# A change to a kernel

A Trainium2 kernel in Tile. Each change is traced through the code before it is run; then its result is given, and at the end why.

## The inputs

From the reference program:

~~~python
D_MODEL = 1024
BATCH = 1
SEQ = 256
DEPTH = 2
CHUNK = 64
Q_BLOCK = 128
NORM_EPS = 1e-6
POOL_WIDTH = D_MODEL // 4
POOL_GROUPS = 4
POOL_GROUP_DIM = POOL_WIDTH // POOL_GROUPS
POOL_WINDOWS = (2, 4, 8, 16)
CONV_WIDTH = D_MODEL // 4
CONV_K = 3
SGU_WIDTH = D_MODEL // 4
SGU_GROUPS = 4
SGU_GROUP_DIM = SGU_WIDTH // SGU_GROUPS
SGU_SEG = 128
DIFF_HEADS = 4
DIFF_QK_DIM = 64
DIFF_V_DIM = 2 * DIFF_QK_DIM
ATTN_WIDTH = DIFF_HEADS * DIFF_V_DIM
REL_BUCKETS = 32
REL_MAX_DIST = 128
N_SOFTMAX_MAPS = 2 * DIFF_HEADS
N_BRANCH = 4
D_FF = 2816
N_EXPERTS = 8
TOP_K = 2
D_FF_EXPERT = 3584
N_DENSE = (DEPTH + 1) // 2
N_MOE = DEPTH // 2
OFF_POOL = 0
OFF_CONV = OFF_POOL + POOL_WIDTH
OFF_SGU = OFF_CONV + 3 * CONV_WIDTH
OFF_ATTN = OFF_SGU + 2 * SGU_WIDTH
OFF_GATE = OFF_ATTN + 3 * ATTN_WIDTH
IN_COLS = OFF_GATE + N_BRANCH * D_MODEL
N_MEM = 256
GROUP_WIDTH = 512
D_MIX = 4 * GROUP_WIDTH
RET_HEADS = 4
RET_HEAD_DIM = 128
RET_CHUNK = 128
ROPE_BASE = 10000.0
SSD_HEADS = 8
def setup_inputs(seed=0):
    out = dict(first_inputs(seed))
    for name, value in second_inputs(seed + 1).items():
        if name != "x":
            out[name + "_2"] = value
    return out
def setup_inputs(seed=0):
    import zlib
    import numpy as np
    out = dict(_drawn_inputs(seed))
    spreads = {}
    factors = {'sgu_ln_g': 3.755,
     'k_norm_g': 2.695,
     'post_norm_g_2': 3.976,
     'conv_b_2': 3.446,
     'd_skip_2': 8.0,
     'ssd_norm_g_2': 5.257,
     'mem_norm_g_2': 8.0}
    for name, (base, spread) in spreads.items():
        noise = np.random.default_rng([zlib.crc32(name.encode()), seed]).standard_normal(out[name].shape)
        drawn = base * np.exp(spread * noise) if base else spread * noise
        out[name] = jnp.asarray(drawn.astype(out[name].dtype))
    for name, factor in factors.items():
        out[name] = (out[name] * factor).astype(out[name].dtype)
    return out
~~~

## The kernel

This version passes the check below. Parts that the changes do not touch are left out, as marked.

~~~python
import math
from contextlib import ExitStack
import numpy as np
import concourse.bass as bass
import concourse.tile as tile
from concourse import mybir
F32 = mybir.dt.float32
F32R = mybir.dt.float32r
I32 = mybir.dt.int32
U32 = mybir.dt.uint32
AF = mybir.ActivationFunctionType
ALU = mybir.AluOpType
AX = mybir.AxisListType
PSUM = bass.MemoryType.PSUM
EPS = 1e-6
D = 1024
FF = 2816
FE = 3584
NE = 8
NEG = -1e30
MAGIC = 1597463007 + (1 << 30) - (1 << 22)
COLS = {}
def _cols_plan():
    n = 0
    def add(name, w):
        nonlocal n
        COLS[name] = n
        n += w
# ... lines 29 to 45 left out
NCOLS = _cols_plan()
ROWS = {"dl_0": 0, "dl_1": 256}
# ... lines 48 to 50 left out
NROWS = 560
C_ID, C_TRIU, C_TRIL, C_ONES, C_STRICT, C_MASK, C_NEG, C_IOTA = 0, 128, 256, 384, 512, 640, 1024, 1408
NCST = 1536
C_SEL = 1536
# ... lines 55 to 97 left out
def _rg(a, n):
    return [(a, a + n)]
# ... lines 100 to 104 left out
    def put(key, *spec, later=False):
        plan[key] = len(order)
        order.append(spec)
        stages.append(stage)
        if not later:
            use.append(plan[key])
# ... lines 111 to 118 left out
        def gates(b):
            for i in range(4):
                put(("a", l, "g", b, i), "w_in", (l,), 0, 8, _rg(3072 + b * 1024 + 256 * i, 256))
        def branch(b):
            nm = ("w_branch_pool", "w_branch_conv", "w_branch_sgu", "w_branch_attn")[b]
            if b < 3:
                put(("a", l, "b", b, 0), nm, (l,), 0, 2, _rg(0, 1024))
            else:
                for i in range(2):
                    put(("a", l, "b", b, i), nm, (l,), 0, 4, _rg(512 * i, 512))
# ... lines 129 to 138 left out
    def memkv(l, *parts):
        for p in parts:
            put(("b", l, "mkv", p), "w_mem_kv_2", (l,), 0, 8, _rg(256 * p, 256))
    def layer_b(l):
        def p(nm, i, c0):
            put(("b", l, nm, i), "w_in_2", (l,), 0, 8, _rg(c0 + 256 * i, 256))
# ... lines 145 to 187 left out
LATE = 3
W_OUT_ORDER = (2, 3, 4, 5, 0, 1, 6, 7)
PLAN, ORDER, STAGES, USE = weight_plan()
NT = len(ORDER)
BANKS = {"ps": 2, "ac": 4, "tr": 2}
def _size(ap):
    n = 1
    for d in ap.shape[1:]:
        n *= d
    return n
class Clock:
    def __init__(self):
        self.at = dict.fromkeys(("PE", "ACT", "DVE", "POOL", "DMA"), 0.0)
        self.ready, self.last, self.rings = {}, {}, {}
    def op(self, eng, cost, outs, ins, after=0.0, lag=0.1):
        t = max([self.at[eng], after] + [self.ready.get(x, 0.0) + (lag if self.ready.get(x + "/e") != eng else 0.0)
                                         for x in ins + outs])
        self.at[eng] = t + cost
        for x in outs:
            self.ready[x] = t + cost
            self.ready[x + "/e"] = eng
        for x in ins + outs:
            self.last[x] = max(self.last.get(x, 0.0), t + cost)
    def when(self, needs):
        t = 0.0
        for a in needs:
            if isinstance(a, str):
                r = self.rings.get(a[:2], [])
                back = BANKS[a[:2]] + 1 - int(a[2:] or 1)
                t = max(t, self.last.get(r[-back], 0.0) if len(r) >= back else 0.0)
            else:
                t = max(t, self.ready.get(a.tensor.name, 0.0))
        return t
    def ring(self, key, bufs, ap):
        r = self.rings.setdefault(key, [])
        if len(r) >= bufs:
            self.ready[ap.tensor.name] = self.last.get(r[-bufs], 0.0)
        r.append(ap.tensor.name)
TABLES = {AF.Exp: 0, AF.Tanh: 0, AF.Gelu: 1, AF.Silu: 2, AF.Ln: 3}
def aps_func(args, kw):
    return next((a for a in args if isinstance(a, AF)), kw.get("func"))
class Engine:
    def __init__(self, real, name, clock):
        self.real, self.name, self.clock, self.table = real, name, clock, None
    def __getattr__(self, what):
        f = getattr(self.real, what)
        def call(*args, **kw):
# ... lines 235 to 244 left out
            if self.name == "PE":
                n = _size(out)
                c = 0.107 if what == "transpose" else n * (0.000417 if ins[0].dtype == F32R else 0.00167)
            elif self.name == "ACT":
                c = 0.09 + n * 0.00083
                fn = aps_func(args, kw)
                if fn in TABLES and TABLES[fn] != self.table:
                    self.table = TABLES[fn]
                    c += 1.28
            elif self.name == "DVE":
                c = 0.07 + n * (0.00062 if what in ("tensor_scalar", "tensor_copy", "memset") else 0.00104)
            else:
# ... lines 257 to 265 left out
class Prog:
    NW, NH, NM, HEAP = 4, 3, 2, 37
    SPARE = 1, 4, 4
    def __init__(self, tc, io, only=None):
# ... lines 270 to 272 left out
        self.V, self.S, self.G, self.T = (Engine(e, n, self.clock) for e, n in (
            (nc.vector, "DVE"), (nc.scalar, "ACT"), (nc.gpsimd, "POOL"), (nc.tensor, "PE")))
        self.seq = [i for i in USE if only is None or STAGES[i] in only]
        self.used = self.prepped = self.loaded = 0
        self.no_load = self.no_prep = self.only_ring = len(self.seq)
        self.raw, self.ready = {}, {}
        self.out = {"w": 0, "m": 0, "h": 0}
# ... lines 280 to 282 left out
    def h(self, dt=F32, name="h"):
        if self.ring is not None:
            t = self.ring[name].pop(0)
            self.ring[name].append(t)
            return t
        return self.hp.tile([128, 512], dt, tag="h", name=name)
    def sm(self, n, name="sm", dt=F32):
        return self.sp.tile([128, 32], dt, tag="s", name=name)[:, :n]
    def psb(self, tag):
        bufs = BANKS[tag]
        t = self.pp.tile([128, 512], F32, tag=tag, name=tag, bufs=bufs)
        self.clock.ring(tag, bufs, t)
        return t
    def col(self, name, j=0, n=1):
        c = COLS[name] + j
        return self.cols[:, c:c + n]
    def row(self, name, n):
        c = ROWS[name]
        return self.rows[:, c:c + n]
    def rsqrt(self, src, n, scale):
        V = self.V
        v, y, t = self.sm(n), self.sm(n), self.sm(n)
        V.tensor_scalar(v, src, -0.5 * scale, -0.5 * EPS, op0=ALU.mult, op1=ALU.add)
        yi = y.bitcast(I32)
        V.tensor_scalar(yi, v.bitcast(I32), 1, None, op0=ALU.logical_shift_right)
        V.tensor_scalar(yi, yi, -1, MAGIC, op0=ALU.mult, op1=ALU.add)
        for _ in range(3):
            if n < 3:
                for i in range(n):
                    c = slice(i, i + 1)
                    V.scalar_tensor_tensor(t[:, c], y[:, c], v[:, c], y[:, c], op0=ALU.mult, op1=ALU.mult)
            else:
# ... lines 315 to 318 left out
    def split(self, src, scale=None):
        H, L = self.h(F32R, "sH"), self.h(F32R, "sL")
        self.split_to(H, L, src, scale)
        return H, L
    def split_to(self, H, L, src, scale=None):
        if scale is None:
            self.S.activation(H, src, AF.Copy)
            self.V.tensor_tensor(L, src, H.bitcast(F32), op=ALU.subtract)
        else:
            self.S.activation(H, src, AF.Copy, scale=scale)
            self.V.scalar_tensor_tensor(L, src, scale, H.bitcast(F32), op0=ALU.mult, op1=ALU.subtract)
    SLACK = 3.5
    def task(self, g):
        self.tasks.append([g, None])
    def step(self, t):
        try:
            t[1] = next(t[0])
        except StopIteration:
            self.tasks.remove(t)
            return True
        return t[1] is not False
    def tick(self):
        c = self.clock
        going = True
        while going:
            going = False
            for t in list(self.tasks):
                pe = c.at["PE"]
                if max(c.at["DVE"], c.at["ACT"]) > pe + self.SLACK:
                    return
                if t[1] is not False and c.when(t[1] or ()) > pe + 0.1:
                    continue
                if self.step(t):
                    going = True
                    break
    def until(self, cond):
        while not cond():
            for t in sorted(self.tasks, key=lambda t: self.clock.when(t[1] or ())):
                if self.step(t):
                    break
            else:
                raise AssertionError("no step left")
    def finish(self):
        self.until(lambda: not self.tasks)
    def load(self, src, kind="w", parts=1):
        if kind == "h":
            w = [self.h(F32, "wraw") for _ in range(4)]
        elif kind == "m":
            w = [self.pm.tile([128, 2048], F32, tag="m", name="wm", bufs=self.NM)]
# ... lines 368 to 377 left out
    def raw_tile(self):
        w = self.wp.tile([128, 2048], F32, tag="w", name="w", bufs=self.NW)
        self.clock.ring("w", self.NW, w)
        return w
    def pair(self):
        H = self.wp.tile([128, 2048], F32R, tag="wh", name="wh", bufs=self.NH)
        L = self.wp.tile([128, 2048], F32R, tag="wl", name="wl", bufs=self.NH)
        self.clock.ring("wh", self.NH, H)
        self.clock.ring("wl", self.NH, L)
        return H, L
    def prep(self, w, HL):
        for _ in self.prep_steps(w, HL):
            pass
        return HL
    def prep_steps(self, w, HL):
        H, L = HL
        n = 2048 // len(w)
        for i, a in enumerate(w):
            sl = slice(i * n, i * n + n)
            self.S.activation(H[:, sl], a, AF.Copy)
            self.V.tensor_tensor(L[:, sl], a, H[:, sl].bitcast(F32), op=ALU.subtract)
            yield
    def room(self):
        if self.out["w"] < self.NW:
            return "w"
        if self.loaded >= self.only_ring:
            return None
        if self.pm is not None and self.out["m"] < self.NM:
            return "m"
        if self.out["h"] < self.spare:
            return "h"
    def loads(self):
        while self.loaded < self.no_load:
            kind = self.room()
            if kind is None:
                return
            self.raw[self.loaded] = kind, self.load(self.io["wts"][self.seq[self.loaded]], kind,
                                                    parts=1 if self.loaded else 4)
            self.out[kind] += 1
            self.loaded += 1
    def ahead(self, n=None):
        end = min(self.used + (self.depth if n is None else n), self.no_prep)
        self.loads()
        while self.prepped < end:
            kind, w = self.raw.pop(self.prepped)
            self.ready[self.prepped] = self.prep(w, self.pair())
            self.prepped += 1
            self.out[kind] -= 1
            del w
            self.loads()
    def next_steps(self):
        if self.prepped > self.used + 1 or self.prepped >= self.no_prep:
            return
        self.loads()
        kind, w = self.raw.pop(self.prepped)
        HL = self.ready[self.prepped] = self.pair()
        self.prepped += 1
        if len(w) == 1:
            w = [w[0][:, i:i + 512] for i in range(0, 2048, 512)]
        yield from self.prep_steps(w, HL)
        self.out[kind] -= 1
    def W(self, key, early=False):
        assert self.seq[self.used] == PLAN[key], (key, self.seq[self.used])
        if early or self.used not in self.ready:
            self.ahead(self.NH)
        self.used += 1
        return self.ready.pop(self.used - 1)
    def mm_w(self, out, W, X, nk, ncols, c0, k0=0, start=True, stop=True):
        H, L = W
        mm = self.T.matmul
        XH, XL = X
        for k in range(nk):
            a = k * ncols + c0
            mm(out, lhsT=H[:, a:a + 128], rhs=XH[k0 + k], start=start and k == 0, stop=False)
            mm(out, lhsT=H[:, a:a + 128], rhs=XL[k0 + k], start=False, stop=False)
            mm(out, lhsT=L[:, a:a + 128], rhs=XH[k0 + k], start=False, stop=stop and k == nk - 1)
    def mm_t(self, outs, W, X, nk, ncols, t, k0=0, start=True, stop=True, c0=0):
        H, L = W
        mm = self.T.matmul
        XH, XL = X
        n = min(512, ncols // len(outs))
        ts = slice(t * 128, t * 128 + 128)
        for k in range(nk):
            for xs, ws, first, last in ((XH, H, True, False), (XH, L, False, False), (XL, H, False, True)):
                for i, o in enumerate(outs):
                    a = k * ncols + c0 + i * n
                    mm(o, lhsT=xs[k0 + k][:, ts], rhs=ws[:, a:a + n],
                       start=start and k == 0 and first, stop=stop and k == nk - 1 and last)
    def four(self):
        return [[self.psb("ac") for _ in range(2)] for _ in range(2)]
    def add(self, acc, key, X, k0=0, start=False):
        W = self.W(key)
        for t in range(2):
            self.mm_t(acc[t], W, X, 2, 1024, t, k0=k0, start=start, stop=False)
            if t == 0:
                self.ahead()
            self.tick()
    def tail(self, acc, steps):
        held = []
        n = len(steps)
        for i, (key, X, k0) in enumerate(steps):
            held.append(self.W(key))
            self.ahead(n - 1 - i)
            self.mm_t(acc[0], held[i], X, 2, 1024, 0, k0=k0, start=False, stop=i == n - 1)
            self.tick()
        yield 0, acc[0]
        for i, (key, X, k0) in enumerate(steps):
            if i < n - 1:
                self.mm_t(acc[1], held[i], X, 2, 1024, 1, k0=k0, start=False, stop=False)
                self.ahead(self.NH - n + i + 1)
                self.tick()
            else:
# ... lines 490 to 493 left out
    def proj_w(self, key, X):
        W = self.W(key)
        ps = self.psb("ps")
        for j in range(2):
            self.mm_w(ps[:, j * 256:j * 256 + 256], W, X, 8, 256, j * 128)
            if j == 0:
                self.ahead()
                self.tick()
        return ps
    def proj_t(self, key, X):
        W = self.W(key)
        ps = self.psb("ps")
        for t in range(2):
            self.mm_t([ps[:, t * 256:t * 256 + 256]], W, X, 8, 256, t)
            if t == 0:
                self.ahead()
                self.tick()
        return ps
    def keep(self, ps, name):
        o = self.h(F32, name)
        self.S.activation(o, ps, AF.Copy)
        return o
    def transposed(self, blocks, tag="tr"):
        ps = self.psb(tag)
        for j, b in enumerate(blocks):
            self.T.transpose(ps[:, j * 128:j * 128 + 128], b, self.ident)
        return ps
    def norm_rows(self, x, rows):
        V, S = self.V, self.S
        ss, s1 = self.sm(4), self.sm(2)
        xr = [self.xrp.tile([128, D], F32, tag="xr", name="xr") for _ in range(2)]
        both = isinstance(rows, tuple)
        for t, acc in rows:
            for i in range(2):
                sl = slice(i * 512, i * 512 + 512)
                if acc is not None:
                    V.tensor_tensor(x[t][:, sl], x[t][:, sl], acc[i], op=ALU.add)
                S.activation(xr[t][:, sl], x[t][:, sl], AF.Square, accum_out=ss[:, 2 * t + i:2 * t + i + 1])
            if both:
                continue
            V.tensor_tensor(s1[:, t:t + 1], ss[:, 2 * t:2 * t + 1], ss[:, 2 * t + 1:2 * t + 2], op=ALU.add)
            r = self.rsqrt(s1[:, t:t + 1], 1, 1.0 / D)
            V.tensor_scalar(xr[t], x[t], r, None, op0=ALU.mult)
        if both:
            V.tensor_tensor(s1, ss[:, 0:4:2], ss[:, 1:4:2], op=ALU.add)
            r = self.rsqrt(s1, 2, 1.0 / D)
            for t in range(2):
                V.tensor_scalar(xr[t], x[t], r[:, t:t + 1], None, op0=ALU.mult)
        return xr
    def norm_T(self, x, g, rows, filler=None):
        xr = self.norm_rows(x, rows)
        if filler:
            self.depth = 1
            filler()
            self.depth = self.NH - 1
        beside = self.next_steps()
        X = [], []
        for _ in self.finish_T(lambda t, k: xr[t][:, k * 128:k * 128 + 128], g, X,
                                ("tr", "tr", "ac", "ac")):
            next(beside, None)
        for _ in beside:
            pass
        self.ahead(2)
        return X
    def finish_T(self, block, g, X, tags=("tr",) * 4):
        turned = [None] * 4
        def turn(kp):
            turned[kp] = self.transposed([block(t, 2 * kp + kk) for kk in range(2) for t in range(2)], tags[kp])
        for kp in range(4):
            if tags[3] != "tr" and kp == 0:
                for i in range(4):
                    turn(i)
            elif tags[3] == "tr":
                turn(kp)
            ps = turned[kp]
            H, L = self.h(F32R, "xH"), self.h(F32R, "xL")
            for kk in range(2):
                sl = slice(kk * 256, kk * 256 + 256)
                self.split_to(H[:, sl], L[:, sl], ps[:, sl], scale=g[:, 2 * kp + kk:2 * kp + kk + 1])
                X[0].append(H[:, sl])
                X[1].append(L[:, sl])
            yield "tr",
    def setup(self, es):
        tc, nc, io = self.tc, self.nc, self.io
        cp = es.enter_context(tc.tile_pool(name="const", bufs=1))
        self.wp = es.enter_context(tc.tile_pool(name="wts", bufs=3))
        self.sp = es.enter_context(tc.tile_pool(name="small", bufs=56))
        self.xrp = es.enter_context(tc.tile_pool(name="xr", bufs=2))
        self.pp = es.enter_context(tc.tile_pool(name="psum", bufs=2, space=PSUM))
        self.hp = es.enter_context(tc.tile_pool(name="heap", bufs=self.HEAP))
        self.x = [cp.tile([128, D], F32, name=f"x{t}") for t in range(2)]
        self.cst = cp.tile([128, NCST], F32, name="cst")
        self.cols = cp.tile([128, NCOLS], F32, name="cols")
        self.rows = cp.tile([128, NROWS], F32, name="rows")
        for t in range(2):
            nc.sync.dma_start(self.x[t], io["x"][t * 128:t * 128 + 128, :])
        nc.sync.dma_start(self.cst[:, 0:512], io["cst"][:, 0:512])
        nc.sync.dma_start(self.cols, io["cols"])
        self.loads()
        nc.sync.dma_start(self.cst[:, 512:NCST], io["cst"][:, 512:NCST])
        nc.sync.dma_start(self.rows, bass.AP(tensor=io["rows"].tensor, offset=io["rows"].offset,
                                             ap=[[0, 128], [1, NROWS]]))
        self.rt = cp.tile([128, 32], F32, name="rt")
        self.rt2 = cp.tile([128, 32], F32, name="rt2")
        self.cnt = cp.tile([1, 1], I32, name="cnt")
        self.ident = self.cst[:, C_ID:C_ID + 128]
    def load_row(self, src, n):
        out = []
        for i in range(n):
            t = self.h(F32, "row")
            self.S.dma_start(t, bass.AP(tensor=src.tensor, offset=src.offset + i * 512,
                                                ap=[[0, 128], [1, 512]]))
            out.append(t)
        return out
    def bias_tiles(self):
        nc, io = self.nc, self.io
        self.rc = self.pa.tile([128, 512], F32, name="rc")
        ca = self.h(F32, "ca")
        rb = self.pa.tile([32, 8], F32, name="rb")
        self.B = self.pa.tile([128, 8, 256], F32, name="B")
        self.G.dma_start(ca, io["cst_a"][:, 512:1024])
# ... lines 615 to 617 left out
        ps = self.psb("tr")
# ... lines 619 to 621 left out
        scr = self.scr.tile([8, 384], F32, name="scr")
# ... lines 623 to 632 left out
            ps = self.psb("tr")
# ... lines 634 to 636 left out
    def lam(self, l):
        V, S = self.V, self.S
# ... lines 639 to 651 left out
    def sgu(self, l, vg, ug, wT, bc):
        V, T = self.V, self.T
# ... lines 654 to 662 left out
        ps = self.psb("ac")
# ... lines 664 to 670 left out
        for j in range(2):
            sl = slice(j * 256, j * 256 + 256)
            V.scalar_tensor_tensor(sg[:, sl], ps[:, sl], self.col(f"lng_{l}", j), bc[:, sl],
                                   op0=ALU.mult, op1=ALU.add)
# ... lines 675 to 677 left out
    def pool(self, l, pad, pw):
        V, T = self.V, self.T
        pa = self.padp.tile([128, 2, 272], F32, tag="pad", name="padb")
# ... lines 681 to 683 left out
        def tail(j, s, src):
            r = slice(64 * s, 64 * s + 64)
            V.tensor_tensor(pv[r, j], src[r, j, 16:272], rc[r, j], op=ALU.mult)
        V.tensor_tensor(pa[:, :, 1:272], pad[:, :, 1:272], pad[:, :, 0:271], op=ALU.add)
        tail(0, 0, pa)
        pb = self.padp.tile([128, 2, 272], F32, tag="pad", name="padc")
# ... lines 690 to 698 left out
        ps = self.psb("ac")
# ... lines 700 to 702 left out
        H, L = self.h(F32R, "ypH"), self.h(F32R, "ypL")
        for j in range(2):
            sl = slice(j * 256, j * 256 + 256)
            self.split_to(H[:, sl], L[:, sl], ps[:, sl], scale=self.col(f"psc_{l}", j))
        self.Y[0] = self.halves((H, L))
    def attn(self, l, qk, ss, v, nlam, subg):
        V, S, T = self.V, self.S, self.T
        rs = self.rsqrt(ss, 32, 1.0 / 64)
        qkT = [None] * 4
        def scaled(i):
            z = qk[i].rearrange("p (g d) -> p g d", d=64)
            V.tensor_tensor(z, z, rs[:, 8 * i:8 * i + 8, None].to_broadcast([128, 8, 64]), op=ALU.mult)
        def turned(i):
            ps = self.transposed([qk[i][:, t * 256 + hh * 128:t * 256 + hh * 128 + 128]
                                  for hh in range(2) for t in range(2)])
            qkT[i] = self.h(F32, "qkT")
            S.activation(qkT[i], ps, AF.Copy, scale=self.col(f"{'qk'[i // 2]}g_{l}"))
        def logits(m, heads, qs, n):
            ps = self.psb("ac")
            for a, hd in enumerate(heads):
                o = (hd % 2) * 256
                r = slice(64 * m, 64 * m + 64)
                T.matmul(ps[:, a * n:a * n + n], lhsT=qkT[hd // 2][r, o + qs:o + qs + 128],
                         rhs=qkT[2 + hd // 2][r, o:o + n], start=True, stop=True)
# ... lines 727 to 736 left out
        def combine(pa, pb, n, heads):
            (p0, s0), (p1, s1) = pa, pb
            V.reciprocal(s0, s0)
            V.reciprocal(s1, s1)
            V.tensor_scalar(s1, s1, nlam, None, op0=ALU.mult)
            for a in range(len(heads)):
                sl = slice(a * n, a * n + n)
                V.tensor_scalar(p0[:, sl], p0[:, sl], s0[:, a:a + 1], None, op0=ALU.mult)
                V.scalar_tensor_tensor(p0[:, sl], p1[:, sl], s1[:, a:a + 1], p0[:, sl], op0=ALU.mult, op1=ALU.add)
            return p0
        def a_T(i, a1):
            out = []
            for hh in range(2):
                hd = 2 * i + hh
                tr = self.transposed([a0[:, hd * 128:hd * 128 + 128], a1[:, hh * 256:hh * 256 + 128],
                                      a1[:, hh * 256 + 128:hh * 256 + 256]])
                aT = self.h(F32, "aT")
                S.activation(aT[:, 0:384], tr[:, 0:384], AF.Copy)
                out.append(aT)
            return out
        def values(i, aTs):
            po = self.psb("ac")
# ... lines 759 to 773 left out
        scaled(2)
        yield qk[0], qk[2], "tr2"
        turned(0)
        turned(2)
        scaled(1)
        scaled(3)
        yield qk[1], qk[3], "tr2"
        turned(1)
        turned(3)
        yield qkT + [self.B, "ac2"]
        A0 = [logits(m, (0, 1, 2, 3), 0, 128) for m in range(2)]
# ... lines 785 to 790 left out
        A1 = [logits(m, (2, 3), 128, 256) for m in range(2)]
        yield a0, a1, A1[0][0], A1[1][0], "tr2"
        aT = a_T(0, a1)
        a1 = combine(*A1, 256, (2, 3))
        yield aT + [a1, "ac", "tr2"]
        values(0, aT)
        aT = a_T(1, a1)
# ... lines 798 to 801 left out
        for i in range(2):
            ov = os[i].rearrange("p (g d) -> p g d", d=128)
            V.tensor_tensor(ov, ov, ro[:, 4 * i:4 * i + 4, None].to_broadcast([128, 4, 128]), op=ALU.mult)
        yield os + ["tr2"]
        y = [self.split(self.transposed([os[i][:, t * 256 + hh * 128:t * 256 + hh * 128 + 128]
                                         for hh in range(2) for t in range(2)]), scale=subg) for i in range(2)]
        self.Y[3] = self.halves(*y)
    @staticmethod
    def halves(*tiles):
        return tuple([t[n][:, j * 256:j * 256 + 256] for t in tiles for j in range(2)] for n in range(2))
    def layer_a(self, l, X, before_out=None, mixed=None):
# ... lines 813 to 817 left out
        pw = self.pa.tile([128, 256], F32, tag="pw", name="pw")
# ... lines 819 to 846 left out
        ps = self.proj_w(("a", l, "pa"), X)
        pad = self.padp.tile([128, 2, 272], F32, tag="pad", name="pada")
# ... lines 849 to 854 left out
        ps = self.proj_w(("a", l, "ch"), X)
        zc = self.padp.tile([128, 2, 272], F32, tag="pad", name="zc")
# ... lines 857 to 860 left out
        for j in range(2):
            sl = slice(j * 256, j * 256 + 256)
            S.activation(yc[:, sl], zc[:, j, 16:272], AF.Copy, scale=self.col(f"cw_{l}", 4 + j))
            for i in (1, 0):
                V.scalar_tensor_tensor(yc[:, sl], zc[:, j, 14 + i:270 + i], self.col(f"cw_{l}", 2 * i + j),
                                       yc[:, sl], op0=ALU.mult, op1=ALU.add)
        ps = self.proj_w(("a", l, "cb"), X)
        V.tensor_tensor(yc, yc, ps, op=ALU.mult)
# ... lines 869 to 872 left out
        def gates(b):
            for i in range(4):
                ps = self.proj_w(("a", l, "g", b, i), X)
                th[b, i] = self.h(F32, "th")
                S.activation(th[b, i], ps, AF.Tanh, scale=0.5)
                self.tick()
        def branch(b):
# ... lines 880 to 882 left out
            for i in range(4):
                if i * 256 % nc_ == 0:
                    W = self.W(("a", l, "b", b, i * 256 // nc_))
                ps = self.psb("ac" if i % 2 else "ps")
# ... lines 887 to 892 left out
                else:
                    G.tensor_tensor(mg[i], mg[i], t_, op=ALU.add)
                if b == 3 and i:
                    mg[i - 1] = self.split(mg[i - 1], scale=0.5)
                if i == 1 or nk == 4 and i == 3:
                    self.ahead()
            if b == 3:
                mg[3] = self.split(mg[3], scale=0.5)
            self.tick()
        gates(0)
# ... lines 903 to 915 left out
        M = self.halves(*mg)
# ... lines 917 to 920 left out
    def ffn(self, X):
        V, S = self.V, self.S
        acc = self.four()
        Y = {}
        for f in range(22):
# ... lines 926 to 931 left out
            V.tensor_tensor(g[:, 0:256], g[:, 0:256], ps[:, 256:512], op=ALU.mult)
            sl = slice(i * 256, i * 256 + 256)
            self.split_to(Y[j][0][:, sl], Y[j][1][:, sl], g[:, 0:256])
            self.tick()
            if i == 0 and 0 < j < 10:
                self.add(acc, ("f", "d", j - 1), self.halves(Y.pop(j - 1)), start=j == 1)
        self.finish()
        return self.tail(acc, [(("f", "d", j), self.halves(Y.pop(j)), 0) for j in (9, 10)])
    def moe(self, rows, fillers, late, close):
# ... lines 941 to 943 left out
        def per(a, n=8):
            return a.rearrange("p (t h) -> p t h", t=2)
# ... lines 946 to 951 left out
        xr = [self.xrp.tile([128, D], F32, tag="xr", name="xr") for _ in range(2)]
        for t, acc in rows:
            for i in range(2):
                sl = slice(i * 512, i * 512 + 512)
                if acc is not None:
                    V.tensor_tensor(self.x[t][:, sl], self.x[t][:, sl], acc[i], op=ALU.add)
# ... lines 958 to 960 left out
        hT = []
        for kp in range(4):
            ps = self.transposed([self.x[t][:, k * 128:k * 128 + 128] for k in (2 * kp, 2 * kp + 1)
                                  for t in range(2)])
            o = self.h(F32, "hT")
            if kp % 2:
                S.activation(o, ps, AF.Copy)
            else:
                V.tensor_copy(o, ps)
            hT.append(o)
        pl = self.psb("ac")
# ... lines 972 to 991 left out
        ps = self.psb("tr")
# ... lines 993 to 1002 left out
        for t in range(2):
            for i in range(2):
                sl = slice(i * 512, i * 512 + 512)
                V.scalar_tensor_tensor(xr[t][:, sl], self.x[t][:, sl], r[:, t:t + 1], grow[i],
                                       op0=ALU.mult, op1=ALU.mult)
# ... lines 1008 to 1013 left out
        def combine():
            V.tensor_scalar(w1, w2, 1.0, None, op0=ALU.add)
            V.reciprocal(w1, w1)
            V.tensor_tensor(w2, w2, w1, op=ALU.mult)
            for o, w in ((o1, w1), (o2, w2)):
                V.tensor_tensor(per(o), per(o), w[:, :, None].to_broadcast([128, 2, 8]), op=ALU.mult)
            V.tensor_tensor(comb, o1, o2, op=ALU.add)
        def gather(pcol, dst):
# ... lines 1022 to 1025 left out
            xs = [], []
            for kq in range(2):
                ps = self.psb("tr")
                for k in range(4):
                    c = (4 * kq + k) * 128
                    for t in range(2):
                        T.matmul(ps[:, k * 128:k * 128 + 128], lhsT=xr[t][:, c:c + 128],
# ... lines 1033 to 1036 left out
            ps = self.psb("tr")
# ... lines 1038 to 1042 left out
        def gate_up(ps, W, X, i):
            self.mm_t([ps], W, X, 4, 512, 0, k0=4 * i, start=i == 0, stop=i == 1)
        def act(ps):
            g = self.h(F32, "g")
            S.activation(g[:, 0:256], ps[:, 0:256], AF.Silu)
            V.tensor_tensor(g[:, 0:256], g[:, 0:256], ps[:, 256:512], op=ALU.mult)
            return g
        def turn(g):
            tr = self.psb("tr")
            for c in range(2):
                T.transpose(tr[:, c * 128:c * 128 + 128], g[:, c * 128:c * 128 + 128], self.ident)
            a = self.h(F32R, "a")
            self.split_to(a[:, 0:256], a[:, 256:512], tr[:, 0:256])
            return [a[:, 0:128], a[:, 128:256]], [a[:, 256:384], a[:, 384:512]]
        def scatter(y, st, ccol):
            ys = [self.split(b) for b in y]
            yield ys[0] + ys[1] + ("tr2", "ac2")
            for t in range(2):
                for i in range(2):
                    ps = self.psb("ac" if t else "tr")
                    for j in range(2):
                        T.matmul(ps, lhsT=st[:, t * 128:t * 128 + 128], rhs=ys[i][j], start=j == 0, stop=j == 1)
                    xs = self.x[t][:, i * 512:i * 512 + 512]
                    V.scalar_tensor_tensor(xs, ps, ccol[t], xs, op0=ALU.mult, op1=ALU.add)
        got = {e: [] for e in range(NE)}
        def prepare(e):
            return gather([posm[:, 8 * t + e:8 * t + e + 1] for t in range(2)], got[e])
        for _ in prepare(0):
# ... lines 1071 to 1075 left out
        for n in range(NE * 14 + 1):
# ... lines 1077 to 1080 left out
                ps = self.psb("ps")
                gate_up(ps, self.W(("m", e, u, 0), early=True), X, 0)
            if n:
                A = turn(g)
# ... lines 1085 to 1087 left out
            if n:
                e1, u1 = divmod(n - 1, 14)
                if u1 == 0:
                    y = [self.psb("ac") for _ in range(2)]
                self.mm_t(y, self.W(("m", e1, u1, 2), early=True), A, 2, 1024, 0, start=u1 == 0, stop=u1 == 13)
                if u1 == 13:
                    self.task(scatter(y, got[e1][0][1],
                                      [comb[:, 8 * t + e1:8 * t + e1 + 1] for t in range(2)]))
                    got.pop(e1)
                if u1 == 5 and e1 + 1 < NE:
                    self.task(prepare(e1 + 1))
                if u1 == LATE and e1 == NE - 1:
                    self.spare = 0
                    late()
# ... lines 1102 to 1113 left out
        with self.tc.If(most > 128):
# ... lines 1115 to 1118 left out
            with self.tc.For_i(0, NE, 1) as ev:
                def weights(u, i):
                    src = io["wts"][bass.ds(ev * 42 + (base + 3 * u + i), 1)]
                    w, HL = raws[0], pairs[0]
                    for z in (raws, pairs):
                        z.append(z.pop(0))
                    nc.sync.dma_start(w, src.rearrange("a p c -> (a p) c"))
                    return self.prep([w], HL)
                one = []
                for _ in gather([rp[:, 8 * t:8 * t + 1] for t in range(2)], one):
                    pass
                X, st = one[0]
                y = [self.psb("ac") for _ in range(2)]
                for u in range(14):
                    ps = self.psb("ps")
                    for i in range(2):
                        gate_up(ps, weights(u, i), X, i)
                    A = turn(act(ps))
# ... lines 1137 to 1144 left out
    def mem_norm(self, l):
# ... lines 1146 to 1160 left out
        for j in range(4):
            V.tensor_scalar(m[j], m[j], r[:, j // 2:j // 2 + 1], None, op0=ALU.mult)
        yield m + ["tr2"]
        X = [], []
        yield from self.finish_T(lambda t, k: m[2 * t + k // 4][:, (k % 4) * 128:(k % 4) * 128 + 128],
                                 self.col(f"mng_{l}", 0, 8), X)
        self.XM[l] = X
    def forget(self, l):
        del self.XM[l]
        self.turning.discard(l)
    def mem_kv(self, l, *parts):
        for p in parts:
            self.until(lambda: l in self.XM)
            ps = (self.proj_w if p < 2 else self.proj_t)(("b", l, "mkv", p), self.XM[l])
            self.kv[l, p] = self.keep(ps, "mkv")
    def silu2(self, ps):
        th = self.h(F32, "s2")
        self.S.activation(th, ps, AF.Tanh, scale=0.5)
        self.V.scalar_tensor_tensor(th, th, 1.0, ps, op0=ALU.add, op1=ALU.mult)
        return th
    def gated(self, yT, s2):
        self.V.tensor_tensor(s2, yT, s2, op=ALU.mult)
        return self.split(s2, scale=0.5)
    def b_consts(self):
        nc, io = self.nc, self.io
        self.dec = self.pb.tile([128, 4, 256], F32, name="dec")
        self.G.dma_start(self.dec, io["cst_b"][:, 0:1024].rearrange("p (h n) -> p h n", h=4))
        self.rope = self.pb.tile([128, 2, 256], F32, name="rope")
        self.G.dma_start(self.rope, io["cst_b"][:, 1024:1536].rearrange("p (h n) -> p h n", h=2))
        self.sel = self.pb.tile([8, 1024], F32, name="sel")
        self.G.dma_start(self.sel, io["cst_b"][0:8, C_SEL:C_SEL + 1024])
        self.mask384 = self.cst[:, C_MASK:C_MASK + 384]
        self.neg384 = self.cst[:, C_NEG:C_NEG + 384]
    def ssd(self, l, X, pads, zs):
        V, S, G, T = self.V, self.S, self.G, self.T
        hw = self.pb.tile([128, 40], F32, tag="hw", name="hw")
        V.tensor_scalar(hw, self.col(f"xw_{l}", 0, 40), 0.5, None, op0=ALU.mult)
        wd = self.pb.tile([128, 128], F32R, tag="wd", name="wd")
        wv = wd.rearrange("p (k a h) -> p k a h", k=8, a=2)
        self.split_to(wv[:, :, 0], wv[:, :, 1], self.col(f"wdt_{l}", 0, 64).rearrange("p (k h) -> p k h", k=8))
        xs = []
        yield wd, "tr"
        ps = self.psb("tr")
# ... lines 1204 to 1209 left out
        ps = self.psb("tr")
# ... lines 1211 to 1219 left out
        S.activation(e_, e_, AF.Exp, scale=-1.0)
# ... lines 1221 to 1231 left out
        delta = self.pb.tile([128, 16], F32, tag="delta", name="delta")
# ... lines 1233 to 1237 left out
        acs, am = [self.pb.tile([128, 16], F32, tag=n, name=n) for n in ("acs", "am")]
        aT = self.pb.tile([8, 256], F32, tag="aT", name="aT")
# ... lines 1240 to 1260 left out
                ps = self.psb("tr")
# ... lines 1262 to 1266 left out
                ps = self.psb("tr")
# ... lines 1268 to 1287 left out
            ps = self.psb("ac")
# ... lines 1289 to 1294 left out
        yb = [self.psb("ac") for _ in range(2)]
        def decay(hp):
            pg = self.psb("tr")
# ... lines 1298 to 1316 left out
        def apply(hp, es):
            for h, e in zip((2 * hp, 2 * hp + 1), es):
                sl = slice(64 * h, 64 * h + 64)
                T.matmul(yb[0][:, sl], lhsT=e[:, 0:128], rhs=xdt[0][:, sl], start=True, stop=True)
                T.matmul(yb[1][:, sl], lhsT=e[:, 128:256], rhs=xdt[0][:, sl], start=True, stop=False)
                T.matmul(yb[1][:, sl], lhsT=e[:, 256:384], rhs=xdt[1][:, sl], start=False, stop=True)
# ... lines 1323 to 1347 left out
        for cp in range(2):
            ps = self.transposed([xd[t][:, c * 128:c * 128 + 128] for c in (2 * cp, 2 * cp + 1) for t in range(2)])
            H, L = self.h(F32R, "yH"), self.h(F32R, "yL")
# ... lines 1351 to 1355 left out
    def stick(self, qT, kT, v, gates):
        V, S, T = self.V, self.S, self.T
# ... lines 1358 to 1363 left out
            ps = self.psb("ac")
# ... lines 1365 to 1380 left out
            ps = self.psb("tr")
# ... lines 1382 to 1391 left out
            po = self.psb("ac")
# ... lines 1393 to 1400 left out
    def rope_(self, ps, name):
        V, S, G = self.V, self.S, self.G
        sw, o = self.h(F32, "sw"), self.h(F32, name)
        S.activation(sw[0:64, :], ps[64:128, :], AF.Copy)
        S.activation(sw[64:128, :], ps[0:64, :], AF.Copy)
        three = [z.rearrange("p (h t) -> p h t", h=2) for z in (o, ps, sw)]
        V.tensor_tensor(three[0], three[1], self.rope[:, 0:1, :].to_broadcast([128, 2, 256]), op=ALU.mult)
        G.tensor_tensor(three[2], three[2], self.rope[:, 1:2, :].to_broadcast([128, 2, 256]), op=ALU.mult)
        G.tensor_tensor(o, o, sw, op=ALU.add)
        return o
    def retention(self, qk, v, gates):
        V, T = self.V, self.T
# ... lines 1413 to 1417 left out
            ps = self.psb("ac")
# ... lines 1419 to 1429 left out
            po = self.psb("ac")
# ... lines 1431 to 1460 left out
    def memory(self, l, q, gates):
        V, S, T = self.V, self.S, self.T
# ... lines 1463 to 1465 left out
        def weights(h):
            i, a = h // 2, (h % 2) * 256
            ps = self.psb("ac")
# ... lines 1469 to 1479 left out
            for t in range(2):
                V.tensor_scalar(p[h][:, t * 256:t * 256 + 256], p[h][:, t * 256:t * 256 + 256], s_[:, t:t + 1], None,
                                op0=ALU.mult)
        def turn(h):
            tr = self.transposed([p[h][:, t * 256 + mb * 128:t * 256 + mb * 128 + 128]
                                  for mb in range(2) for t in range(2)])
            pT[h] = self.keep(tr, "mpT")
# ... lines 1487 to 1498 left out
            po = self.psb("ac")
# ... lines 1500 to 1506 left out
    def layer_b(self, l, X, before_out=None):
        G, S = self.G, self.S
# ... lines 1509 to 1514 left out
        for i in range(4):
            ps = self.proj_w(("b", l, "x", i), X)
            pad = self.padp.tile([128, 2, 272], F32, tag="pad", name="padx")
# ... lines 1518 to 1544 left out
        tiles = self.Y["r"] + self.Y["x"] + self.Y["s"] + self.Y["m"]
        Y = self.halves(*tiles)
# ... lines 1547 to 1551 left out
    def post_norm(self, rows, post):
        V, S = self.V, self.S
# ... lines 1554 to 1567 left out
    def pools(self, name):
        es = ExitStack()
        p = es.enter_context(self.tc.tile_pool(name=name, bufs=1))
        self.padp = es.enter_context(self.tc.tile_pool(name="pad" + name, bufs=4))
        return p, es.close
    def run(self):
        tc, nc, io = self.tc, self.nc, self.io
        def todo(name):
            return self.only is None or name in self.only
        def memory_of(l):
            if l not in self.turning:
                self.turning.add(l)
                self.task(self.mem_norm(l))
        with ExitStack() as es:
            es.enter_context(tc.manual_schedule())
            self.scr = es.enter_context(tc.tile_pool(name="scr", bufs=1, space=bass.MemoryType.DRAM))
# ... lines 1584 to 1593 left out
            def room_for_experts():
                close_a()
                self.pm = em.enter_context(tc.tile_pool(name="pm", bufs=self.NM))
                self.spare = self.SPARE[0]
            if todo("a0"):
                rows = self.layer_a(0, self.norm_T(self.x, self.col("n1_0", 0, 8), rows), lambda: memory_of(0))
            if todo("ffn"):
                memory_of(0)
                X = self.norm_T(self.x, self.col("n2_0", 0, 8), rows, lambda: self.mem_kv(0, 0))
                rows = self.ffn(X)
                del X
            if todo("a1"):
# ... lines 1606 to 1609 left out
                X = [self.norm_T(self.x, self.col("n1_1", 0, 8), rows, lambda: self.mem_kv(0, 1))]
# ... lines 1611 to 1614 left out
            if todo("moe"):
                if not todo("a1"):
                    self.pm = em.enter_context(tc.tile_pool(name="pm", bufs=self.NM))
                memory_of(0)
                def second():
                    self.mem_kv(0, 3)
                    self.forget(0)
                    self.spare = self.SPARE[1]
                def third():
                    if todo("b0"):
                        self.mem_kv(1, 0)
                def close():
                    em.close()
                    self.pm = None
                def late():
                    if todo("b0"):
                        memory_of(1)
# ... lines 1632 to 1638 left out
            if todo("b0"):
# ... lines 1640 to 1646 left out
                X = self.norm_T(self.x, self.col("pre_0", 0, 8), rows, lambda: self.mem_kv(1, 1))
# ... lines 1648 to 1650 left out
            if todo("b1"):
                memory_of(1)
                X = self.norm_T(self.x, self.col("pre_1", 0, 8), rows, lambda: self.mem_kv(1, 2, 3))
# ... lines 1654 to 1662 left out
def pack(inputs):
    g = {k: np.asarray(v) for k, v in inputs.items()}
    wts = np.empty((NT, 128, 2048), np.float32)
# ... lines 1666 to 1674 left out
    def put(name, v):
        cols[:, COLS[name]:COLS[name] + v.shape[1]] = v
    def by_part(v):
        return v.reshape(-1, 128).T
    for l in range(2):
# ... lines 1680 to 1684 left out
        put(f"qg_{l}", np.tile(g["q_norm_g"][l], 2)[:, None])
        put(f"kg_{l}", np.tile(g["k_norm_g"][l], 2)[:, None])
# ... lines 1687 to 1706 left out
SHAPES = dict(x=(256, D), mem=(256, D), wts=(NT, 128, 2048), cols=(128, NCOLS), rows=(1, NROWS), rel_bias=(32, 8),
              sgu_wT=(2, 128, 512), sgu_bc=(2, 128, 512), pool_w=(2, 128, 256), n2row=(1, D), post=(2, D),
              cst=(128, NCST), cst_a=(128, 1024), cst_b=(128, 2560))
def kernel(**inputs):
    import concourse.bacc as _bacc
    from concourse.bass_utils import run_bass_kernel_spmd as _run
    arrays = {f"in_{k}_dram": np.ascontiguousarray(v) for k, v in pack(inputs).items()}
    nc = _bacc.Bacc("TRN2", target_bir_lowering=False, num_devices=1)
    io = {k: nc.dram_tensor(f"in_{k}_dram", s, F32, kind="ExternalInput").ap() for k, s in SHAPES.items()}
    io["out"] = nc.dram_tensor("out_0_dram", (256, D), F32, kind="ExternalOutput").ap()
    with tile.TileContext(nc) as tc:
        Prog(tc, io).run()
    r = _run(nc, [arrays], core_ids=[0])
    return r.results[0]["out_0_dram"].reshape(1, 256, D)
~~~

## The check

Each version is built for the chip and then run in the instruction-level simulator with its race detector on. The run must end, and the outputs must be finite and agree with the reference within bounds. A version can fail by a data race, a semaphore race, a deadlock, NaN or inf, wrong values, a read of memory that it has not written, or a refusal by the build. The simulator fills memory that was never written with NaN and refuses most reads of bytes that still belong to an earlier tile. Tile gives a tile its slot at its first write; tiles of one tag take their slots in the order in which the code first writes them, while other ready work may be reordered; a deadlock over slots is found when the kernel is built. The race detector takes semaphore waits and drains, with what follows from them, as order. Queue order serves between TensorE's matmuls and transposes, except in the row-tile case below; on another engine it does not order a compute instruction's write after an earlier compute instruction's read, whatever the distance. It also counts as data races, when nothing orders them, two engines on one PSUM bank and 32-partition quadrant, reads included; two matmuls from different row tiles of one tiling mode into one bank and quadrant; and two Pool instructions in which different Q7 cores both read or both write the same 16 partitions, the cores being counted from each operand's start partition. A wait on an engine's compute instruction covers its earlier compute instructions. Most reads of SBUF or PSUM bytes last written under another tensor's name are refused, padding included.

## Change 1, to the kernel above

~~~diff
--- before.py
+++ after.py
@@ -426,7 +426,7 @@
             del w
             self.loads()
     def next_steps(self):
-        if self.prepped > self.used + 1 or self.prepped >= self.no_prep:
+        if self.prepped > self.used or self.prepped >= self.no_prep:
             return
         self.loads()
         kind, w = self.raw.pop(self.prepped)
@@ -549,30 +549,28 @@
         beside = self.next_steps()
         X = [], []
         for _ in self.finish_T(lambda t, k: xr[t][:, k * 128:k * 128 + 128], g, X,
-                                ("tr", "tr", "ac", "ac")):
+                                ("tr", "ac")):
             next(beside, None)
         for _ in beside:
             pass
         self.ahead(2)
         return X
-    def finish_T(self, block, g, X, tags=("tr",) * 4):
-        turned = [None] * 4
-        def turn(kp):
-            turned[kp] = self.transposed([block(t, 2 * kp + kk) for kk in range(2) for t in range(2)], tags[kp])
-        for kp in range(4):
-            if tags[3] != "tr" and kp == 0:
-                for i in range(4):
-                    turn(i)
-            elif tags[3] == "tr":
-                turn(kp)
-            ps = turned[kp]
-            H, L = self.h(F32R, "xH"), self.h(F32R, "xL")
-            for kk in range(2):
-                sl = slice(kk * 256, kk * 256 + 256)
-                self.split_to(H[:, sl], L[:, sl], ps[:, sl], scale=g[:, 2 * kp + kk:2 * kp + kk + 1])
-                X[0].append(H[:, sl])
-                X[1].append(L[:, sl])
-            yield "tr",
+    def finish_T(self, block, g, X, tags=("tr", "tr")):
+        def turn(kq):
+            return [self.transposed([block(t, 4 * kq + b + kk) for kk in (0, 2) for t in range(2)], tags[kq])
+                    for b in range(2)]
+        ahead = [turn(0), turn(1)] if tags[1] != "tr" else []
+        for kq in range(2):
+            ps = ahead[kq] if ahead else turn(kq)
+            HL = [(self.h(F32R, "xH"), self.h(F32R, "xL")) for _ in range(2)]
+            for k in range(4):
+                b, sl = k % 2, slice(k // 2 * 256, k // 2 * 256 + 256)
+                H, L = (z[:, sl] for z in HL[b])
+                self.split_to(H, L, ps[b][:, sl], scale=g[:, 4 * kq + k:4 * kq + k + 1])
+                X[0].append(H)
+                X[1].append(L)
+                if k % 2:
+                    yield "tr2" if k == 3 else "tr",
     def setup(self, es):
         tc, nc, io = self.tc, self.nc, self.io
         cp = es.enter_context(tc.tile_pool(name="const", bufs=1))
~~~

### Trace

1. The diff, in order.
- `next_steps`: the guard `self.prepped > self.used + 1` becomes `self.prepped > self.used`. It touches which weight pair (tags `wh`, `wl`) is prepared beside a norm.
- `norm_T`: the tags tuple shrinks from four entries to `("tr", "ac")`.
- `finish_T`: `turn` now makes two PSUM tiles per call, each holding blocks of stride two. The heap tiles `xH`, `xL` come two pairs at a time, and the yields sit after k=1 and k=3 with needs "tr" and "tr2". The default tags become `("tr", "tr")`, which `mem_norm` uses.

2. The guard in `next_steps`. With used=u and prepped=u, one pair is prepared beside the norm, and `self.ahead(2)` then prepares u+1. With prepped=u+1, the generator returns at its first `next`, and `ahead(2)` runs `while self.prepped < end` with end=u+2, which makes the same pair later. With prepped=u+2, nothing happens in either place. No more than three pairs are taken ahead, and `W` still finds `self.used` in `ready` or calls `ahead(self.NH)`. `self.out[kind] -= 1` is still reached, because `for _ in beside: pass` drains the generator. This hunk only delays work.

3. Indices in `finish_T`. For kq=0, b=0 the list is `block(t, 0 + 0 + kk)` with kk 0 then 2, t inside, so columns are k0t0, k0t1, k2t0, k2t1. For b=1 they are k1t0, k1t1, k3t0, k3t1. The reader takes `b, sl = k % 2, k // 2 * 256`:
- k=0 reads tile 0, columns 0:256, which is block 0.
- k=1 reads tile 1, columns 0:256, which is block 1.
- k=2 reads tile 0, columns 256:512, which is block 2.
- k=3 reads tile 1, columns 256:512, which is block 3.

For kq=1 the blocks are 4 to 7. The scale is `g[:, 4 * kq + k:...]`, the matching column. `X[0]` receives H for blocks 0..7 in order, so `XH[k0 + k]` means what it did. The values agree.

4. Heap tiles. `HL` makes H0, L0, H1, L1 by `self.h`. First writes: k=0 writes H0 and L0, k=1 writes H1 and L1, the same order as the calls. Four tiles are opened before a yield instead of two, and the total stays 8. Every half is written by `split_to` before X is used. Nothing is read unwritten.

5. PSUM in `norm_T`. `tags[1]` is "ac", so `ahead = [turn(0), turn(1)]` takes two `tr` and two `ac` tiles, as the four separate tags did. Between yields only `next(beside, None)` runs, and its body is `S.activation` and `V.tensor_tensor` on weights. No PSUM tile is requested while the four are live. Each bank is a separate tile, and 2+4+2 banks fill the eight; a full `[128, 512]` F32 tile is one 2 KiB bank. That path holds.

6. PSUM in `mem_norm`. Here `tags[1] == "tr"`, so `turn(kq)` takes both `tr` slots (`BANKS` gives 2). Old code: one `ps` per trip, both splits emitted, then `yield "tr",`; no `tr` tile had reads still to come across a yield. New code: after k=1 the generator yields with columns 256:512 of both tiles unread. Question: can other code take a `tr` tile between that yield and the k=2 and k=3 splits?

7. Whether the task is really left at that yield. `tick` skips a task when `c.when(t[1]) > pe + 0.1`. For "tr", `back = 2 + 1 - 1 = 2`, so `when` is the last use of `r[-2]`, tile 0. Take PE at time p at the step. Eight transposes at 0.107 end at p+0.856; tile 0 is ready at p+0.428. The k=0 split: ACT from p+0.528 to about p+0.83, then DVE from p+0.93 to about p+1.27. The limit is p+0.956. So 1.27 exceeds it even with idle ACT and DVE; `tick` leaves the task suspended and control goes back to the main code.

8. Which main code follows. `memory_of(0)` starts in `layer_a` as `before_out`; the printed `add` and `tail` take no `tr`, and the filler `self.mem_kv(0, 0)` runs `until(lambda: l in self.XM)` before `finish_T`. Those places close as far as printed lines show. `late()` is another matter: at `u1 == LATE` of the last expert it calls `memory_of(1)`, and trips u1=4 to 13 each run `A = turn(g)`, whose first line is `tr = self.psb("tr")`. The place of `self.tick()` in this loop is in left-out lines, so the exact trip is not settled, but ten trips alternate with the task's steps. Scatter tasks also take `tr` tiles.

9. Following one such trip. Slots: tile 0 of `mem_norm` in slot 0, tile 1 in slot 1, both with reads still to be emitted. `turn(g)` emits transposes into a third `tr` tile, which needs slot 0; its release depends on all accessors of tile 0, the k=2 split included. Then `self.split_to(a[:, 0:256], a[:, 256:512], tr[:, 0:256])` puts an ACT copy that reads the third tile. Only at a later tick does the k=2 split enter ACT's order, behind that copy. The cycle: the PE transpose waits for the k=2 split on ACT and DVE; the ACT copy of `turn(g)` waits for the PE transpose; the k=2 split stands behind that copy. The Trainium skill states that ScalarE and VectorE queues are strict FIFO, so the later split cannot pass.

10. Could the builder put the k=2 split first? Ordinary Tile scheduling may move ready work forward, and the split would then be ready. The kernel enters `tc.manual_schedule()`, whose name, with the hand-kept `Clock`, points to emission in code order, which keeps the cycle. How that mode treats ready work is not printed, so some doubt stays. The needs strings do not help: "tr" in `when` only chooses the time of a step and reserves no slot against `turn(g)`.

11. Weighing. Indices, scales, heap order and the `norm_T` path hold; the weight guard only shifts work. The fault is the pair of live `tr` tiles across the middle yield in `mem_norm`, met when `memory_of(1)` runs beside the expert loop's `turn(g)`. The forecast is a cycle over the two `tr` slots, found while the kernel is built; a pass would need reordering under `manual_schedule` or a tick placement that always resumes the task before the next `tr` tile.

Verdict before the run: it deadlocks (chance of passing: 24 in 100).

### Result

The version deadlocked.

~~~text
DeadlockException: Deadlock detected!
Tile tr_16425 (needed by I-16426, InstMatmult from kernel.py::235) is waiting for a slot of tag 'tr' (without tag= or offset=, a tile's tag is its name) of pool 'psum' (bufs=2); all of that tag's slots are held by tr_16388, tr_16393.
Tile w_16435 (needed by I-16436, InstDMACopy from kernel.py::375) is waiting for a slot of tag 'w' (without tag= or offset=, a tile's tag is its name) of pool 'wts' (bufs=4); all of that tag's slots are held by w_16287, w_16308, w_16331, w_16411.
If the tiles on a line above must be live at the same time, raise bufs= for their tag or give some of them another tag.
  line 1715, in kernel: with tile.TileContext(nc) as tc:
~~~

## Trying a fix

Steps 6 to 9 found it: `tr_16388` and `tr_16393` are the two live tiles of `turn(kq)`, and `tr_16425` is likely the tile of `turn(g)`; waiting `w_16435` likely follows from it. The repair can emit all four splits before a task using only `tr` yields.

~~~diff
--- before.py
+++ after.py
@@ -570,5 +570,5 @@
                 X[0].append(H)
                 X[1].append(L)
-                if k % 2:
+                if k == 3 or k % 2 and ahead:
                     yield "tr2" if k == 3 else "tr",
     def setup(self, es):
~~~

In `mem_norm` every read of both `tr` tiles now enters the order before another task can ask for a slot, so the cycle cannot form. `norm_T` keeps its four yields, since `ahead` is filled there. Four heap tiles still open per step, as in the failing version, with the same total of eight. Shifted ticks and weight preparation could expose a second deadlock over heap or weight slots, but a pass is likely. Chance of passing: 85 in 100.

The patched version passed the check.

The run confirms that the deadlock over `tr` is gone once every split is emitted before a `tr`-only task yields; the `w` line went with it. It does not confirm `turn(g)` as requester, which stays likely, and the patched version was not run on a chip. The patch cures the fault. It gives up the middle yield in `mem_norm`, so four splits fall in one step.

## Why change 1 failed

A new tile of a tag needs a release that depends on every access of the tile whose slot it takes; Tile's slot rule and the message decide the case. Before the change, the `mem_norm` path emitted all reads of a `tr` tile before its `yield "tr",`. In `norm_T` the middle yield is harmless, because only weight preparation runs there.

On a chip. The build stops while the instructions are being ordered, so no program exists and nothing reaches a chip.

The trace in hindsight. The forecast was right. Steps 6 and 7 decided it: two `tr` tiles with unread halves across the middle yield, and a clock limit of p+0.956 against p+1.27, which recounts correctly.

Step 9's choice of `turn(g)` as the requester stays likely: `kernel.py::235` lies in the shared engine wrapper, and the message names no caller. Step 8's "Those places close as far as printed lines show" is thinly supported, since printed `attn` takes `tr` through `transposed` and the part of `layer_a` that calls `before_out` is left out. Step 10's doubt about reordering is settled for this build: nothing moved the late splits ahead.

To carry over. When a change makes a generator task hold one or more tiles of one tag across a yield, compare their number with the tag's bufs and check whether code run during the yield asks for that tag before the held tiles' last reads are emitted.
